# A change to a kernel

A Trainium2 kernel in raw Bass. Each change is traced through the code before it is run; then its result is given, and at the end why.

## The inputs

From the reference program:

~~~python
D_MODEL = 1024
BATCH = 1
SEQ = 1024
DEPTH = 1
CHUNK = 64
PLE_DIM = 256
EPS = 1e-6
LRU_WIDTH = D_MODEL // 2
LRU_BLOCKS = 8
LRU_BLOCK = LRU_WIDTH // LRU_BLOCKS
CONV_WIDTH = 4
LRU_C = 8.0
N_Q_HEADS = 8
N_KV_HEADS = 2
HEAD_DIM = 64
Q_GROUP = N_Q_HEADS // N_KV_HEADS
WINDOW = 128
WINDOW_CHUNKS = WINDOW // CHUNK
ATTN_WIDTH = N_Q_HEADS * HEAD_DIM
KV_WIDTH = N_KV_HEADS * HEAD_DIM
MIX_WIDTH = LRU_WIDTH + ATTN_WIDTH
IN_WIDTH = 2 * LRU_WIDTH + ATTN_WIDTH + 2 * KV_WIDTH
D_FF = 4 * D_MODEL
NEG_INF = -1e30
kernel_name = "hymba_rglru_swa_sink_alibi_block"
_drawn_inputs = setup_inputs
def setup_inputs(seed: int = 0) -> dict:
    key = jax.random.key(seed)
    ks = jax.random.split(key, 24)
    f32 = jnp.float32
    def nrm(k, shape, scale):
        return jax.random.normal(k, shape, f32) * scale
    def gain(k, shape):
        return 1.0 + 0.05 * jax.random.normal(k, shape, f32)
    a0 = jax.random.uniform(ks[10], (DEPTH, LRU_WIDTH), f32, 0.9, 0.999)
    base = a0 ** (1.0 / LRU_C)
    lam = jnp.log(base) - jnp.log1p(-base)
    return {
        "x": nrm(ks[0], (BATCH, SEQ, D_MODEL), 1.0),
        "p": nrm(ks[1], (DEPTH, BATCH, SEQ, PLE_DIM), 1.0),
        "g_mix": gain(ks[2], (DEPTH, D_MODEL)),
        "w_in": nrm(ks[3], (DEPTH, D_MODEL, IN_WIDTH), D_MODEL ** -0.5),
        "w_conv": nrm(ks[4], (DEPTH, CONV_WIDTH, LRU_WIDTH), CONV_WIDTH ** -0.5),
        "b_conv": nrm(ks[5], (DEPTH, LRU_WIDTH), 0.02),
        "w_lru_a": nrm(ks[6], (DEPTH, LRU_BLOCKS, LRU_BLOCK, LRU_BLOCK), LRU_BLOCK ** -0.5),
        "b_lru_a": nrm(ks[7], (DEPTH, LRU_WIDTH), 0.02),
        "w_lru_i": nrm(ks[8], (DEPTH, LRU_BLOCKS, LRU_BLOCK, LRU_BLOCK), LRU_BLOCK ** -0.5),
        "b_lru_i": nrm(ks[9], (DEPTH, LRU_WIDTH), 0.02),
        "lru_lambda": lam,
        "sinks": nrm(ks[11], (DEPTH, N_Q_HEADS), 0.5),
        "g_lru_out": gain(ks[12], (DEPTH, LRU_WIDTH)),
        "g_attn_out": gain(ks[13], (DEPTH, ATTN_WIDTH)),
        "w_out": nrm(ks[14], (DEPTH, MIX_WIDTH, D_MODEL), MIX_WIDTH ** -0.5),
        "g_ffn": gain(ks[15], (DEPTH, D_MODEL)),
        "w_ff1": nrm(ks[16], (DEPTH, D_MODEL, D_FF), D_MODEL ** -0.5),
        "w_ff2": nrm(ks[17], (DEPTH, D_FF, D_MODEL), D_FF ** -0.5),
        "g_ple": gain(ks[18], (DEPTH, D_MODEL)),
        "w_ple_gate": nrm(ks[19], (DEPTH, D_MODEL, D_MODEL), D_MODEL ** -0.5),
        "w_ple_proj": nrm(ks[20], (DEPTH, PLE_DIM, D_MODEL), PLE_DIM ** -0.5),
        "g_final": gain(ks[21], (D_MODEL,)),
    }
def setup_inputs(seed=0):
    import zlib
    import numpy as np
    out = dict(_drawn_inputs(seed))
    spreads = {}
    factors = {'b_lru_a': 21.369, 'b_lru_i': 8.0, 'g_ple': 25.929}
    for name, (base, spread) in spreads.items():
        noise = np.random.default_rng([zlib.crc32(name.encode()), seed]).standard_normal(out[name].shape)
        drawn = base * np.exp(spread * noise) if base else spread * noise
        out[name] = __import__('jax').numpy.asarray(drawn.astype(out[name].dtype))
    for name, factor in factors.items():
        out[name] = (out[name] * factor).astype(out[name].dtype)
    return out
~~~

## The kernel

This version passes the check below. Parts that the changes do not touch are left out, as marked.

~~~python
from contextlib import ExitStack
import numpy as np
import concourse.bass as bass
from concourse import mybir
F32 = mybir.dt.float32
F32R = mybir.dt.float32r
ALU = mybir.AluOpType
ACT = mybir.ActivationFunctionType
AX = mybir.AxisListType
P = 128
SEQ = 1024
D = 1024
KD = D // P
HALF = SEQ // 2
LRU = D // 2
LT = LRU // P
ATT = D // 2
HD = 64
NQ, NKV = 8, 2
CHUNK = 64
KVW = NKV * HD
IN_W = 2 * LRU + ATT + 2 * KVW
FF = 4 * D
PLE = 256
EPS = 1e-6
NEG_INF = -1e30
UNITS = SEQ // (2 * CHUNK)
PAD = CHUNK
PIECE = 2048
HP = PIECE // 2
QP = HP // 2
STAGES = 4
IN_PIECES = IN_W // 256
OUT_PIECES = 4
FF_BLOCK = 256
FF_BLOCKS = FF // FF_BLOCK
GATE_PIECES = D // 256
PARTS = ((0, HALF), (HALF, HALF // 2), (HALF + HALF // 2, HALF // 2))
LAST = len(PARTS) - 1
FF_FIRST = IN_PIECES + OUT_PIECES
GATE_FIRST = FF_FIRST + 2 * FF_BLOCKS
IN_GROUPS = 4 * IN_PIECES
L_GROUPS = 16
A_GROUPS = 16
L0 = IN_GROUPS
A0 = L0 + L_GROUPS
MAIN_GROUPS = A0 + A_GROUPS
IN_BANKS = 4
OUT_BANKS = 3
A_BANKS = (1, 2, 0, 3)
GATE_AT = [5, 9, 13, 17]
H_MIX, H_LRU, H_ATT, H_FFN, H_PLE = 0, 16, 24, 32, 48
SS_MIX, SS_LRU, SS_ATT, SS_FFN, SS_PLE, SS_FIN = 0, 2, 4, 6, 8, 10
SQ_TILES = [8, 8, 4, 4, 4, 4, 8, 8, 8, 8] + [KD] * len(PARTS)
SQ_BY = [sum(SQ_TILES[:n + 1]) for n in range(len(SQ_TILES))]
RING = 2
POOL_OUT, DVE_OUT = (6, 7), (0, 1, 2, 3, 4, 5)
OUT_AT = {14: ((0, 0), (1, 0)), 15: ((2, 0), (3, 0)), 16: ((4, 0),), 17: ((5, 0),), 18: ((6, 0),), 19: ((7, 0),),
          21: ((0, 1), (1, 1)), 22: ((2, 1), (3, 1), (4, 1)), 23: ((5, 1), (6, 1), (7, 1))}
LAST_STORES = (slice(0, 1), slice(1, 3), slice(6, 8), slice(3, 5), slice(5, 6))
RING_FREE = 2
VEC = {}
for _name, _n in (("g_mix", KD), ("w_conv", 4 * LT), ("b_conv", LT), ("b_lru_a", LT), ("b_lru_i", LT),
                  ("lru_lambda", LT), ("g_lru_out", LT), ("g_attn_out", LT), ("g_ffn", KD), ("g_ple", KD),
                  ("g_final", KD), ("sinks", 8)):
    VEC[_name] = slice(sum(v.stop - v.start for v in VEC.values()), sum(v.stop - v.start for v in VEC.values()) + _n)
NVEC = sum(v.stop - v.start for v in VEC.values())
def build(nc, x, p, vectors, gates_w, w_in, w_out, w_ff1, w_ff2, w_ple_gate, w_ple_proj, alibi, out):
    ctx = ExitStack()
    with ctx:
        KB = 1024
        base = -(-(nc.sbuf_base) // 32) * 32
        def at(name, offset, shape, dt=F32):
            return nc.alloc_sbuf_tensor_at(name, shape, dt, offset=base + offset)
        def sem(name):
            return ctx.enter_context(nc.semaphore(name))
        XT, HH, HL, WH, WL, ST = 0, 32 * KB, 64 * KB, 96 * KB, 112 * KB, 128 * KB
        T, Y, G, Q = 144 * KB, 160 * KB, 176 * KB, 192 * KB
        KV = 208 * KB
        xT = at("xT", XT, [P, KD, SEQ])
        h_hi = at("h_hi", HH, [P, KD, SEQ], F32R)
        h_lo = at("h_lo", HL, [P, KD, SEQ], F32R)
        w_hi = at("w_hi", WH, [P, 2, PIECE], F32R)
        w_lo = at("w_lo", WL, [P, 2, PIECE], F32R)
        stage = at("stage", ST, [P, STAGES, HP])
        gate_w = at("gate_w", Q, [P, 2, LT, P])
        sq = at("sq", T, [P, RING, HALF])
        acc = at("acc", T + 4 * KB, [P, SEQ])
        lru_r = at("lru_r", T, [P, SEQ])
        lru_i = at("lru_i", T + 4 * KB, [P, SEQ])
        lru_u = at("lru_u", T + 8 * KB, [P, SEQ])
        lru_x = at("lru_x", T + 12 * KB, [P, SEQ])
        yl = at("yl", Y, [P, LT, SEQ])
        gl = at("gl", G, [P, LT, SEQ])
        r_lru = at("r_lru", G + 4 * KB, [P, SEQ])
        qT = at("qT", Q, [P, SEQ // CHUNK, LT, CHUNK])
        kT = at("kT", KV, [P, PAD + SEQ])
        vT = at("vT", KV + 4 * (PAD + SEQ), [P, PAD + SEQ])
        v_win = at("v_win", T + 8 * KB, [P, SEQ // CHUNK, P])
        prob = at("prob", G, [P, 2, 1024])
        probT = at("probT", G + 8 * KB, [P, 1024])
        bias = at("bias", G + 12 * KB, [P, 512])
        scaled = at("scaled", T + 8 * KB, [P, 2, HALF])
        r_ffn = at("r_ffn", KV, [P, SEQ])
        u_hi = at("u_hi", Y, [P, 2, SEQ], F32R)
        u_lo = at("u_lo", Y + 8 * KB, [P, 2, SEQ], F32R)
        relu = at("relu", G, [P, 2, HALF])
        usq = at("usq", G + 4 * KB, [P, 2, HALF])
        pT = at("pT", G + 8 * KB, [P, 2, SEQ])
        pT_hi = at("pT_hi", T, [P, 2, SEQ], F32R)
        pT_lo = at("pT_lo", T + 8 * KB, [P, 2, SEQ], F32R)
        pw_hi = at("pw_hi", Q, [P, PIECE], F32R)
        pw_lo = at("pw_lo", Q + 8 * KB, [P, PIECE], F32R)
        gt = at("gt", G, [P, 2, HALF])
        r_fin = at("r_fin", KV, [P, SEQ])
        sq2 = at("sq2", G + 4 * KB, [P, RING, HALF])
        acc2 = at("acc2", KV + 4 * (PAD + SEQ), [P, SEQ])
        o_ring = at("o_ring", Y, [P, KD, HALF])
        at_byte = KV + 2 * 4 * (PAD + SEQ)
        small = {}
        for name, shape in (("r_mix", [P, SEQ]), ("ident", [P, P]), ("ones", [P, P]), ("vec", [P, NVEC]),
                            ("nsink", [P, 8]), ("eps", [P, 1]),
                            ("lam", [P, 6, LT]), ("nmax", [P, 2, 8]), ("smax", [P, 2, 8]),
                            ("esink", [P, 2, 8]), ("den", [P, 2, 8])):
            small[name] = at(name, at_byte, shape)
            at_byte += -(-4 * int(np.prod(shape[1:])) // 32) * 32
        r_mix, ident, ones, vec = (small[n] for n in ("r_mix", "ident", "ones", "vec"))
        nsink, eps, lam = (small[n] for n in ("nsink", "eps", "lam"))
        nmax, smax, esink, den = (small[n] for n in ("nmax", "smax", "esink", "den"))
        (v_mix, v_conv, v_bconv, v_ba, v_bi, v_lam, v_lru, v_att, v_ffn, v_ple, v_fin, sink) = (
            vec[:, VEC[n]] for n in VEC)
        c_tanh, c_exp = lam[:, 4, :], lam[:, 5, :]
        bank = [ctx.enter_context(nc.psum_tensor(f"bank{i}", [P, HALF], F32)) for i in range(8)]
        x_in = [sem(f"x_in{i}") for i in range(8)]
        stage_in = [sem(f"stage_in{i}") for i in range(STAGES)]
        vec_in, gatew_in, bias_in, p_in = sem("vec_in"), sem("gatew_in"), sem("bias_in"), sem("p_in")
        first_w_in, first_x_in, last_done = sem("first_w_in"), sem("first_x_in"), sem("last_done")
        first_high, first_low = sem("first_high"), sem("first_low")
        out_ready = [sem(f"out_ready{k}") for k in range(KD)]
        out_done = [sem(f"out_done{pair}") for pair in range(KD // 2)]
        consts, w_split, sq_used, p_ready, pool_chain = (
            sem(n) for n in ("consts", "w_split", "sq_used", "p_ready", "pool_chain"))
        main_done, gates_done, ss_done, vt_done, s_done, pt_done, o_done, ff1_done, ff2_done, gate_done, ple_done = (
            sem(n) for n in ("main_done", "gates_done", "ss_done", "vt_done", "s_done", "pt_done", "o_done",
                             "ff1_done", "ff2_done", "gate_done", "ple_done"))
        w_high, h_high, sq_done, rms_done, lam_exp, gates_sig, lru_tanh, lru_exp, lru_root = (
            sem(n) for n in ("w_high", "h_high", "sq_done", "rms_done", "lam_exp", "gates_sig", "lru_tanh",
                             "lru_exp", "lru_root"))
        gelu_done, vt_read, exp_done, pt0_read, u_high, pp_high, gate_sig, x_scaled = (
            sem(n) for n in ("gelu_done", "vt_read", "exp_done", "pt0_read", "u_high", "pp_high", "gate_sig",
                             "x_scaled"))
        dve_chain, lam_abs, lam_ready, h_ready, main_free, conv_done, lru_m2, state_done = (
            sem(n) for n in ("dve_chain", "lam_abs", "lam_ready", "h_ready", "main_free", "conv_done", "lru_m2",
                             "state_done"))
        y_done, y_normed, s_read, max_done, den_done, pt1_read, o_read, pads_ready = (
            sem(n) for n in ("y_done", "y_normed", "s_read", "max_done", "den_done", "pt1_read", "o_read",
                             "pads_ready"))
        relu_done, u_sq, u_ready, y_added, pp_ready, gate_scaled, x_gated, fin_ready = (
            sem(n) for n in ("relu_done", "u_sq", "u_ready", "y_added", "pp_ready", "gate_scaled", "x_gated",
                             "fin_ready"))
        def half(hf):
            return slice(hf * HALF, (hf + 1) * HALF)
        def ffn_number(k, hf):
            return H_FFN + 8 * (k // 4) + 4 * hf + k % 4
        def q_tile(j, hf):
            return qT[:, hf * 8:(hf + 1) * 8, j, :]
        def by_chunk(ap):
            return ap.rearrange("p (c q) -> p c q", q=CHUNK)
        def slot(n):
            return (n - (n > GATE_FIRST)) % 2
        def main_bank(g):
            if g < L0:
                return bank[g % IN_BANKS], g - IN_BANKS if g >= IN_BANKS else None
            if g < A0:
                i = (g - L0) % OUT_BANKS
                if g - L0 < OUT_BANKS:
                    return bank[i], max(q for q in range(L0) if q % IN_BANKS == i)
                return bank[i], g - OUT_BANKS
            i = A_BANKS[(g - A0) % 4]
            if g - A0 < 4:
                return bank[i], max(q for q in range(L0, A0) if (q - L0) % OUT_BANKS == i) if i < OUT_BANKS else None
            return bank[i], g - 4
        def piece_free(eng, n):
            if n < IN_PIECES:
                eng.wait_ge(main_done, 4 * (n + 1))
            else:
                eng.wait_ge(main_done, IN_GROUPS + 8 * (n - IN_PIECES + 1))
        def tokens(part):
            return slice(PARTS[part][0], sum(PARTS[part]))
        def span(n):
            return (half(n % 2), HALF) if n < SS_FIN else (tokens(n - SS_FIN), PARTS[n - SS_FIN][1])
        def ring_tile(ring, q):
            return ring[:, q % RING, :] if q < SQ_BY[SS_FIN] else ring[:, q % RING, 0:PARTS[LAST][1]]
        def result(k, part):
            first, width = PARTS[part]
            return o_ring[:, k, first % HALF:first % HALF + width]
        def add_square(eng, n, i, ring, total):
            q = SQ_BY[n] - SQ_TILES[n] + i
            if n >= 2 and i == 0:
                eng.wait_ge(ss_done, n - 1)
            eng.wait_ge(sq_done, q + 1)
            if q >= 1:
                eng.wait_ge(sq_used, q)
            dst, src = total[:, span(n)[0]], ring_tile(ring, q)
            if i == 0:
                eng.tensor_copy(dst, src).then_inc(sq_used, 1)
            else:
                eng.tensor_tensor(dst, dst, src, ALU.add).then_inc(sq_used, 1)
        block = ctx.enter_context(nc.Block())
        @block.sync
        def _(sp):
            def load_x(i):
                hf, k = i // 4, 2 * (i % 4)
                sp.dma_start(xT[:, k:k + 2, half(hf)], x.rearrange("(k p) t -> p k t", p=P)[:, k:k + 2, half(hf)]
                             ).then_inc(x_in[i], 16)
            def load_half(s, src):
                if s >= STAGES:
                    sp.wait_ge(w_split, s - STAGES + 1)
                sp.dma_start(stage[:, s % STAGES, :], src).then_inc(stage_in[s % STAGES], 16)
            def load_piece(n, w, i):
                for h in range(2):
                    load_half(2 * n + h, w[i, h])
            sp.dma_start(stage[:, 0, 0:QP], w_in[0, 0, :, 0:QP]).then_inc(first_w_in, 16)
            sp.dma_start(vec[:, :], vectors).then_inc(vec_in, 16)
            sp.dma_start(xT[:, 0, half(0)], x[0:P, half(0)]).then_inc(first_x_in, 16)
            sp.dma_start(stage[:, 0, QP:HP], w_in[0, 0, :, QP:HP]).then_inc(stage_in[0], 16)
            sp.dma_start(xT[:, 1, half(0)], x[P:2 * P, half(0)]).then_inc(x_in[0], 16)
            load_x(1)
            load_half(1, w_in[0, 1])
            load_x(2)
            for i in range(3, 8):
                load_x(i)
            for n in range(1, IN_PIECES):
                load_piece(n, w_in, n)
                if n == 1:
                    sp.dma_start(gate_w[:, :, :, :], gates_w).then_inc(gatew_in, 16)
            load_piece(IN_PIECES, w_out, 0)
            sp.wait_ge(y_done, LT)
            sp.dma_start(bias[:, :], alibi).then_inc(bias_in, 16)
            for i in range(1, OUT_PIECES):
                load_piece(IN_PIECES + i, w_out, i)
            with sp.Fori(0, FF_BLOCKS) as b:
                for i in range(4):
                    s0 = 2 * FF_FIRST + i
                    sp.wait_ge(w_split, 4 * b + (s0 - STAGES + 1))
                    sp.dma_start(stage[:, s0 % STAGES, :], (w_ff1 if i < 2 else w_ff2)[b, i % 2]
                                 ).then_inc(stage_in[s0 % STAGES], 16)
            for i in range(1 + GATE_PIECES * len(PARTS)):
                if i == 1:
                    load_piece(GATE_FIRST + i, w_ple_proj, 0)
                else:
                    load_piece(GATE_FIRST + i, w_ple_gate, (0 if i == 0 else i - 1) % GATE_PIECES)
            out_tiles = out.rearrange("(k p) t -> p k t", p=P)
            for part in range(LAST):
                for pair in range(KD // 2):
                    k = 2 * pair
                    sp.wait_ge(out_ready[k], part + 1)
                    sp.wait_ge(out_ready[k + 1], part + 1)
                    sp.dma_start(out_tiles[:, k:k + 2, tokens(part)], result(slice(k, k + 2), part)
                                 ).then_inc(out_done[pair], 16)
            for run in LAST_STORES:
                for k in range(run.start, run.stop):
                    sp.wait_ge(out_ready[k], LAST + 1)
                sp.dma_start(out_tiles[:, run, tokens(LAST)], result(run, LAST)).then_inc(last_done, 16)
            for pair in range(KD // 2):
                sp.wait_ge(out_done[pair], 16 * LAST)
            sp.wait_ge(last_done, 16 * len(LAST_STORES))
        @block.gpsimd
        def _(pool):
            pool.memset(ident[:, :], 0.0).then_inc(pool_chain, 1)
            pool.memset(ones[:, :], 1.0).then_inc(consts, 1)
            pool.memset(eps[:, :], EPS).then_inc(consts, 1)
            pool.wait_ge(pool_chain, 1)
            pool.affine_select(out=ident[:, :], in_=ident[:, :], compare_op=ALU.not_equal, fill=1.0,
                               base=0, pattern=[[-1, P]], channel_multiplier=1).then_inc(consts, 1)
            def low(s, dst=None):
                n = s // 2
                pool.wait_ge(w_high, s + 1)
                o = (s % 2) * HP
                lo, hi = (w_lo[:, slot(n), o:o + HP], w_hi[:, slot(n), o:o + HP]) if dst is None else dst
                pool.tensor_tensor(lo, stage[:, s % STAGES, :], hi, ALU.subtract).then_inc(w_split, 1)
            def sums(n, ring, total):
                for i in range(SQ_TILES[n]):
                    add_square(pool, n, i, ring, total)
            def probs(u):
                pool.wait_ge(den_done, u + 1)
                e = prob[:, u % 2, :].rearrange("p (b k) -> p b k", k=P)
                pool.tensor_tensor(e, e, den[:, u % 2, :].unsqueeze(2).to_broadcast([P, 8, P]),
                                   ALU.mult).then_inc(p_ready, 1)
            pool.wait_ge(w_split, 1)
            low(1)
            for i in range(2, KD):
                add_square(pool, SS_MIX + 1, i, sq, acc)
            for n in range(2, IN_PIECES):
                low(2 * n)
                low(2 * n + 1)
                if n == 5:
                    sums(SS_LRU, sq, acc)
                    sums(SS_LRU + 1, sq, acc)
            low(2 * 7)
            low(2 * 7 + 1)
            probs(0)
            probs(1)
            low(2 * 8)
            low(2 * 8 + 1)
            for p_ in range(8):
# ... lines 307 to 346 left out
        def _(pe):
            def passes(o, whi, wlo, hh, hl, first, last):
                pe.matmul(o, whi, hh, start=first, stop=False)
                pe.matmul(o, whi, hl, start=False, stop=False)
                return pe.matmul(o, wlo, hh, start=False, stop=last)
# ... lines 352 to 385 left out
            def sum_rows(n, total, b):
                pe.wait_ge(sq_used, SQ_BY[n])
                if n >= 1:
                    pe.wait_ge(rms_done, n)
                tok, width = span(n)
                pe.matmul(bank[b][:, 0:width], ones[:, :], total[:, tok], start=True, stop=True
                          ).then_inc(ss_done, 1)
            def gates(j):
                pe.wait_ge(gatew_in, 16)
                pe.wait_ge(conv_done, j + 1)
                for hf in range(2):
                    for i in range(2):
                        b = 4 + 2 * hf + i
                        if j >= 1:
                            pe.wait_ge(gates_sig, 4 * (j - 1) + 2 * hf + i + 1)
                        else:
                            pe.wait_ge(rms_done, SS_MIX + 2)
                        pe.matmul(bank[b][:, :], gate_w[:, i, j, :], lru_x[:, half(hf)], start=True, stop=True
                                  ).then_inc(gates_done, 1)
            def turn_v(i):
                pe.wait_ge(main_free, 4 * 4 + 4)
                pe.wait_ge(pads_ready, 2)
                if i >= 2:
                    pe.wait_ge(vt_read, i - 1)
                else:
                    pe.wait_ge(gates_sig, 16)
                for c in range(4 * i, 4 * i + 4):
                    last = pe.transpose(bank[6 + i % 2][:, (c % 4) * P:(c % 4 + 1) * P],
                                        vT[:, c * CHUNK:c * CHUNK + P], ident[:, :])
                last.then_inc(vt_done, 1)
            def scores(u):
                pe.wait_ge(main_free, IN_GROUPS - (0 if u >= UNITS // 2 else 2))
                for g in range(NKV):
                    if u >= 1:
                        pe.wait_ge(s_read, 2 * (u - 1) + g + 1)
                    else:
                        pe.wait_ge(rms_done, SS_LRU + 2)
                    r = slice(g * HD, (g + 1) * HD)
                    for cp in range(2):
# ... lines 425 to 430 left out
            def turn_p(u):
                pe.wait_ge(p_ready, u + 1)
                for g in range(NKV):
                    if u >= 1:
                        pe.wait_ge(pt0_read if g == 0 else pt1_read, u)
                    else:
                        pe.wait_ge(vt_read, 4)
                    for i in range(4):
                        last = pe.transpose(bank[6 + g][:, i * P:(i + 1) * P],
                                            prob[:, u % 2, (4 * g + i) * P:(4 * g + i + 1) * P], ident[:, :])
                    last.then_inc(pt_done, 1)
# ... lines 442 to 460 left out
            for g in range(4, IN_GROUPS):
# ... lines 462 to 465 left out
                if g in (22, 23):
                    sum_rows(SS_LRU + g - 22, acc, 5)
                if 21 <= g < 25:
                    turn_v(g - 21)
# ... lines 470 to 494 left out
            def ff1(b, hf, m):
                j = 2 * hf + m
                if j == 0:
                    pe.wait_ge(w_split, 4 * b + 2 * (FF_FIRST + 1))
                pe.wait_ge(relu_done, 4 * b + (j + 1))
                for k in range(KD):
                    c = k * 256 + m * P
                    hh, hl = h_hi[:, k, half(hf)], h_lo[:, k, half(hf)]
                    last = passes(bank[j][:, :], w_hi[:, n1, c:c + P], w_lo[:, n1, c:c + P], hh, hl,
                                  k == 0, k == KD - 1)
                last.then_inc(ff1_done, 1)
# ... lines 506 to 583 left out
        def _(act):
            def high(s, dst=None):
                n = s // 2
                act.wait_ge(stage_in[s % STAGES], stage_count(s))
                o = (s % 2) * HP
                hi = w_hi[:, slot(n), o:o + HP] if dst is None else dst
                act.activation(hi, stage[:, s % STAGES, :], ACT.Copy).then_inc(w_high, 1)
            def stage_count(s):
                return 16 * (s // STAGES + 1)
            def split_high(i, src, scale, k, hf):
                dst = h_hi[:, k, half(hf)]
                if H_ATT <= i < H_FFN:
                    dst = by_chunk(dst)
                if scale is None:
                    act.activation(dst, src, ACT.Copy).then_inc(h_high, 1)
                else:
                    act.activation(dst, src, ACT.Copy, scale=scale).then_inc(h_high, 1)
            def square(q, ring, src):
                if q >= RING:
                    act.wait_ge(sq_used, q - RING + 1)
                dst = ring_tile(ring, q)
                if SQ_BY[SS_LRU + 1] <= q < SQ_BY[SS_ATT + 1]:
                    dst = by_chunk(dst)
                act.activation(dst, src, ACT.Square).then_inc(sq_done, 1)
            def root(n, b, dst, width):
                act.wait_ge(ss_done, n + 1)
                tok, cols = span(n)
                act.activation(dst[:, tok], bank[b][:, 0:cols], ACT.Sqrt, bias=eps[:, 0:1],
                               scale=1.0 / width).then_inc(rms_done, 1)
# ... lines 613 to 625 left out
                        act.wait_ge(stage_in[0], 16)
                        act.activation(w_hi[:, 0, QP:HP], stage[:, 0, QP:HP], ACT.Copy).then_inc(w_high, 1)
                    if hf == 0 and k == 2:
                        high(1)
                    if hf == 1 and k == 3:
                        root(SS_MIX, 7, r_mix, D)
            root(SS_MIX + 1, 7, r_mix, D)
            act.wait_ge(w_high, 4)
            act.wait_ge(lam_abs, 1)
            act.activation(lam[:, 1, :], lam[:, 0, :], ACT.Exp, scale=-1.0).then_inc(lam_exp, 1)
            def lru_gates(j):
                if j >= 1:
                    act.wait_ge(state_done, j)
                for hf in range(2):
                    for i, (dst, bv) in enumerate(((lru_r, v_ba), (lru_i, v_bi))):
                        act.wait_ge(gates_done, 4 * j + 2 * hf + i + 1)
                        act.activation(dst[:, half(hf)], bank[4 + 2 * hf + i][:, :], ACT.Sigmoid,
                                       bias=bv[:, j:j + 1]).then_inc(gates_sig, 1)
                act.wait_ge(lam_ready, 1)
                act.wait_ge(gates_sig, 4 * j + 4)
                act.activation(lru_u[:, :], lru_r[:, :], ACT.Tanh, scale=c_tanh[:, j:j + 1]).then_inc(lru_tanh, 1)
                act.wait_ge(lru_tanh, j + 1)
                act.activation(lru_r[:, :], lru_r[:, :], ACT.Exp, scale=c_exp[:, j:j + 1]).then_inc(lru_exp, 1)
            for g in range(IN_GROUPS):
                P_, r = g // 4, g % 4
                if r == 0 and P_ >= 1:
                    n = P_ + 1
                    piece_free(act, n - 2)
                    high(2 * n)
                    high(2 * n + 1)
                if g in GATE_AT:
                    lru_gates(GATE_AT.index(g))
                if g - 1 in GATE_AT:
                    j = GATE_AT.index(g - 1)
                    act.wait_ge(lru_m2, j + 1)
                    act.activation(lru_u[:, :], lru_u[:, :], ACT.Sqrt).then_inc(lru_root, 1)
                if g in (15, 18):
                    for j in (2 * (g == 18), 2 * (g == 18) + 1):
                        act.wait_ge(main_free, 12 if g == 15 else 16)
                        act.activation(gl[:, j, :], gl[:, j, :], ACT.Gelu_apprx_tanh).then_inc(gelu_done, 1)
                if g in (20, 21):
                    hf = g - 20
                    act.wait_ge(state_done, LT)
                    for j in range(LT):
                        act.wait_ge(y_done, j + 1)
                        square(SQ_BY[SS_LRU + hf] - 4 + j, sq, yl[:, j, half(hf)])
                if g in (22, 23):
                    root(SS_LRU + g - 22, 5, r_lru, LRU)
                if 21 <= g < 25:
                    i = g - 21
                    act.wait_ge(vt_done, i + 1)
                    act.wait_ge(state_done, LT)
                    act.activation(v_win[:, 4 * i:4 * i + 4, :], bank[6 + i % 2][:, :].rearrange(
                        "p (c d) -> p c d", d=P), ACT.Copy).then_inc(vt_read, 1)
            def exps(u):
                act.wait_ge(max_done, u + 1)
                for i in range(8):
                    e = prob[:, u % 2, i * P:(i + 1) * P]
                    act.activation(e, e, ACT.Exp, bias=nmax[:, u % 2, i:i + 1],
                                   accum_out=den[:, u % 2, i:i + 1]).then_inc(exp_done, 1)
                act.activation(esink[:, u % 2, :], smax[:, u % 2, :], ACT.Exp).then_inc(exp_done, 1)
            def lru_high(hf):
                act.wait_ge(main_done, IN_GROUPS - 2 + 2 * hf)
                for j in range(LT):
                    act.wait_ge(y_normed, 4 * hf + j + 1)
                    split_high(H_LRU + 4 * hf + j, yl[:, j, half(hf)], None, j, hf)
            lru_high(0)
            exps(0)
            lru_high(1)
            exps(1)
            piece_free(act, 6)
            high(2 * 8)
            high(2 * 8 + 1)
            for u in range(UNITS):
                act.wait_ge(pt_done, 2 * u + 1)
                if u >= 1:
                    act.wait_ge(o_done, u)
                act.activation(probT[:, 0:512], bank[6][:, :], ACT.Copy).then_inc(pt0_read, 1)
                if u == 4:
                    piece_free(act, 7)
                    high(2 * 9)
                    high(2 * 9 + 1)
                if u + 2 < UNITS:
                    exps(u + 2)
                if u in (5, 6):
                    for j in (2 * (u - 5), 2 * (u - 5) + 1):
                        split_high(H_ATT + j, q_tile(j, 0), v_att[:, j:j + 1], LT + j, 0)
                        square(SQ_BY[SS_ATT] - 4 + j, sq, q_tile(j, 0))
            root(SS_ATT, 4, r_mix, ATT)
            act.wait_ge(o_read, UNITS)
            for j in range(LT):
                split_high(H_ATT + 4 + j, q_tile(j, 1), v_att[:, j:j + 1], LT + j, 1)
            for j in range(LT):
                square(SQ_BY[SS_ATT + 1] - 4 + j, sq, q_tile(j, 1))
            piece_free(act, 8)
            high(2 * 10)
            high(2 * 10 + 1)
            root(SS_ATT + 1, 5, r_mix, ATT)
            act.dma_start(pT[:, :, :], p.rearrange("(k q) t -> q k t", q=P)).then_inc(p_in, 16)
            def ffn_high(k, hf):
                act.wait_ge(main_free, A0 + 8 * (k // 4) + 4 * hf + k % 4 + 1)
                if k == 0:
                    act.wait_ge(main_done, A0)
                if k == 4:
                    act.wait_ge(main_done, MAIN_GROUPS - 4 + 4 * hf)
                split_high(ffn_number(k, hf), xT[:, k, half(hf)], v_ffn[:, k:k + 1], k, hf)
            def ffn_square(k, hf):
                act.wait_ge(main_free, A0 + 8 * (k // 4) + 4 * hf + k % 4 + 1)
                square(SQ_BY[SS_FFN + hf] - 8 + k, sq, xT[:, k, half(hf)])
            for k in range(4):
                ffn_square(k, 0)
                ffn_high(k, 0)
            piece_free(act, 9)
            high(2 * FF_FIRST)
            high(2 * FF_FIRST + 1)
            for k in range(4):
                ffn_high(k, 1)
            for k in range(4, KD):
                ffn_square(k, 0)
                ffn_high(k, 0)
            for k in range(4):
                ffn_square(k, 1)
            root(SS_FFN, 7, r_ffn, D)
            for k in range(4, KD):
                ffn_high(k, 1)
                ffn_square(k, 1)
            def ff_high(b, i):
                s0 = 2 * FF_FIRST + 2 + i
                n0, o = s0 // 2, (s0 % 2) * HP
                act.wait_ge(stage_in[s0 % STAGES], 16 * b + stage_count(s0))
                act.activation(w_hi[:, n0 % 2, o:o + HP], stage[:, s0 % STAGES, :], ACT.Copy).then_inc(w_high, 1)
            def ff_block(b, first):
                act.wait_ge(y_added, 16 * b + 4)
                ff_high(b, 0)
                ff_high(b, 1)
                for j in range(4):
                    hf, m = j // 2, j % 2
                    if first and j == 2:
                        root(SS_FFN + 1, 7, r_ffn, D)
                    act.wait_ge(relu_done, 4 * b + (4 + j + 1))
                    act.activation(u_hi[:, m, half(hf)], relu[:, j % 2, :], ACT.Square).then_inc(u_high, 1)
                ff_high(b, 2)
                ff_high(b, 3)
# ... lines 769 to 775 left out
            def ple_high(hf):
                for k in range(KD):
                    act.wait_ge(y_added, 4 + 16 * (FF_BLOCKS - 1) + KD * hf + k + 1)
                    split_high(H_PLE + KD * hf + k, xT[:, k, half(hf)], v_ple[:, k:k + 1], k, hf)
                    square(SQ_BY[SS_PLE + hf] - 8 + k, sq2, xT[:, k, half(hf)])
            def project_high():
                s0 = 2 * (GATE_FIRST + 1)
                for s in (s0, s0 + 1):
                    high(s, pw_hi[:, (s % 2) * HP:(s % 2 + 1) * HP])
            def gate_high(n):
                high(2 * n)
                high(2 * n + 1)
# ... lines 788 to 793 left out
            def sigmoid(q):
                act.wait_ge(gate_scaled, q + 1)
                g = gt[:, q % 2, 0:PARTS[q // KD][1]]
                act.activation(g, g, ACT.Sigmoid).then_inc(gate_sig, 1)
            def final_square(q):
                act.wait_ge(x_gated, 2 * (q + 1))
                square(SQ_BY[SS_FIN - 1] + q, sq2, xT[:, q % KD, tokens(q // KD)])
            def final_scale(k):
                act.wait_ge(sq_done, SQ_BY[SS_FIN + LAST - 1] + k + 1)
                x_k = xT[:, k, tokens(LAST)]
                act.activation(x_k, x_k, ACT.Copy, scale=v_fin[:, k:k + 1]).then_inc(x_scaled, 1)
# ... lines 805 to 822 left out
        def _(dve):
            chained = [0]
            def link(ins):
                chained[0] += 1
                ins.then_inc(dve_chain, 1)
                dve.wait_ge(dve_chain, chained[0])
            def split_low(i, src, scale, k, hf):
                dve.wait_ge(h_high, i + 1)
                o, hi = h_lo[:, k, half(hf)], h_hi[:, k, half(hf)]
                if H_ATT <= i < H_FFN:
                    o, hi = by_chunk(o), by_chunk(hi)
                if scale is None:
                    dve.tensor_tensor(o, src, hi, ALU.subtract).then_inc(h_ready, 1)
                else:
                    dve.scalar_tensor_tensor(out=o, in0=src, scalar=scale, in1=hi, op0=ALU.mult,
                                             op1=ALU.subtract).then_inc(h_ready, 1)
            def invert(n, dst):
                dve.wait_ge(rms_done, n + 1)
                link(dve.reciprocal(dst[:, span(n)[0]], dst[:, span(n)[0]]))
            def evac(g):
                n, hf, m = g // 4, (g % 4) // 2, g % 2
                dve.wait_ge(main_done, g + 1)
                if n < 2:
                    dst = yl[:, 2 * n + m, half(hf)]
                elif n < 4:
                    dst = gl[:, 2 * (n - 2) + m, half(hf)]
                elif n == 4:
                    dst = (kT, vT)[m][:, PAD + hf * HALF:PAD + (hf + 1) * HALF]
                else:
                    dst = q_tile(2 * (n - 5) + m, hf)
                src, r = main_bank(g)[0][:, :], r_mix[:, half(hf)]
                if n >= 5:
                    src, r = by_chunk(src), by_chunk(r)
                dve.tensor_tensor(dst, src, r, ALU.mult).then_inc(main_free, 1)
# ... lines 857 to 877 left out
                link(dve.tensor_scalar(lru_x[:, :], yl[:, j, :], v_conv[:, 12 + j:13 + j], v_bconv[:, j:j + 1],
                                       ALU.mult, ALU.add))
                for s in (1, 2, 3):
                    c = 4 * (3 - s) + j
                    ins = dve.scalar_tensor_tensor(out=lru_x[:, s:], in0=yl[:, j, 0:SEQ - s],
                                                   scalar=v_conv[:, c:c + 1], in1=lru_x[:, s:],
                                                   op0=ALU.mult, op1=ALU.add)
                    if s < 3:
                        link(ins)
                    else:
                        ins.then_inc(conv_done, 1)
            def decays(j):
                dve.wait_ge(lru_exp, j + 1)
                link(dve.scalar_tensor_tensor(out=lru_u[:, :], in0=lru_r[:, :], scalar=1.0, in1=lru_u[:, :],
                                              op0=ALU.add, op1=ALU.mult))
                link(dve.tensor_scalar(lru_r[:, :], lru_u[:, :], -1.0, 1.0, ALU.mult, ALU.add))
                link(dve.scalar_tensor_tensor(out=lru_u[:, :], in0=lru_r[:, :], scalar=1.0, in1=lru_u[:, :],
                                              op0=ALU.add, op1=ALU.mult))
                dve.tensor_scalar(lru_u[:, :], lru_u[:, :], 1e-34, None, ALU.max).then_inc(lru_m2, 1)
                dve.wait_ge(conv_done, j + 1)
                link(dve.tensor_tensor(lru_x[:, :], lru_i[:, :], lru_x[:, :], ALU.mult))
            def states(j):
                dve.wait_ge(lru_root, j + 1)
                link(dve.tensor_tensor(lru_x[:, :], lru_x[:, :], lru_u[:, :], ALU.mult))
                dve.tensor_tensor_scan(yl[:, j, :], lru_r[:, :], lru_x[:, :], 0.0, ALU.mult, ALU.add
                                       ).then_inc(state_done, 1)
            dve.memset(kT[:, 0:PAD], 0.0).then_inc(pads_ready, 1)
            dve.memset(vT[:, 0:PAD], 0.0).then_inc(pads_ready, 1)
            dve.wait_ge(first_high, 1)
            dve.tensor_tensor(w_lo[:, 0, 0:QP], stage[:, 0, 0:QP], w_hi[:, 0, 0:QP], ALU.subtract
                              ).then_inc(first_low, 1)
            dve.wait_ge(vec_in, 16)
            for k in range(KD):
                split_low(H_MIX + k, xT[:, k, half(0)], v_mix[:, k:k + 1], k, 0)
                add_square(dve, SS_MIX, k, sq, acc)
                if k == 0:
                    dve.wait_ge(w_high, 1)
                    dve.tensor_tensor(w_lo[:, 0, QP:HP], stage[:, 0, QP:HP], w_hi[:, 0, QP:HP], ALU.subtract
                                      ).then_inc(w_split, 1)
            dve.scalar_tensor_tensor(out=lam[:, 0, :], in0=v_lam, scalar=-1.0, in1=v_lam, op0=ALU.mult,
                                     op1=ALU.max).then_inc(lam_abs, 1)
            link(dve.tensor_scalar(nsink[:, :], sink, -1.0, None, ALU.mult))
            for k in range(KD):
                split_low(H_MIX + KD + k, xT[:, k, half(1)], v_mix[:, k:k + 1], k, 1)
                if k < 2:
                    add_square(dve, SS_MIX + 1, k, sq, acc)
                if k in (2, 3):
                    w_k = [w[:, 1, (k - 2) * HP:(k - 1) * HP] for w in (w_hi, w_lo)]
                    dve.wait_ge(stage_in[k], 16)
                    dve.wait_ge(w_high, k)
                    dve.wait_ge(w_split, k)
                    dve.tensor_copy(w_k[0], stage[:, k, :]).then_inc(w_high, 1)
                    dve.wait_ge(w_high, k + 1)
                    dve.tensor_tensor(w_k[1], stage[:, k, :], w_k[0], ALU.subtract).then_inc(w_split, 1)
                if k == 7:
                    invert(SS_MIX, r_mix)
            evac(0)
            evac(1)
            invert(SS_MIX + 1, r_mix)
            evac(2)
            evac(3)
            conv(0)
            decay()
            def multiply_y(j):
                dve.wait_ge(gelu_done, j + 1)
                dve.wait_ge(state_done, j + 1)
                dve.tensor_tensor(yl[:, j, :], yl[:, j, :], gl[:, j, :], ALU.mult).then_inc(y_done, 1)
            def norm_y(hf):
                invert(SS_LRU + hf, r_lru)
                for j in range(LT):
                    dve.wait_ge(sq_done, SQ_BY[SS_LRU + hf] - 3 + j)
                    dve.scalar_tensor_tensor(out=yl[:, j, half(hf)], in0=yl[:, j, half(hf)],
                                             scalar=v_lru[:, j:j + 1], in1=r_lru[:, half(hf)],
                                             op0=ALU.mult, op1=ALU.mult).then_inc(y_normed, 1)
            def low_y(hf):
                for j in range(LT):
                    dve.wait_ge(y_normed, 4 * hf + j + 1)
                    split_low(H_LRU + 4 * hf + j, yl[:, j, half(hf)], None, j, hf)
            def softmax_front(u):
                if u >= 2:
                    dve.wait_ge(pt_done, 2 * (u - 1))
                s = prob[:, u % 2, :]
                for g in range(NKV):
                    dve.wait_ge(s_done, 2 * u + g + 1)
                    dve.scalar_tensor_tensor(
                        out=s[:, g * 512:(g + 1) * 512].rearrange("p (c k) -> p c k", c=2),
                        in0=bank[4 + g][:, :].rearrange("p (c k) -> p c k", c=2), scalar=HD ** -0.5,
                        in1=bias[:, g * 256:(g + 1) * 256].unsqueeze(1).to_broadcast([P, 2, 256]),
                        op0=ALU.mult, op1=ALU.add).then_inc(s_read, 1)
                dve.wait_ge(s_read, 2 * u + 2)
                blocks = s.rearrange("p (b k) -> p b k", k=P)
                if u == 0:
                    for g in range(NKV):
                        link(dve.memset(s[:, g * 512:g * 512 + 256].rearrange("p (a k) -> p a k", a=2)[:, :, 0:PAD],
                                        NEG_INF))
                nm, sm = nmax[:, u % 2, :], smax[:, u % 2, :]
                link(dve.tensor_reduce(nm, blocks, AX.X, ALU.max))
                link(dve.scalar_tensor_tensor(out=nm, in0=nm, scalar=-1.0, in1=nsink[:, :], op0=ALU.mult,
                                              op1=ALU.min))
                dve.tensor_tensor(sm, sink, nm, ALU.add).then_inc(max_done, 1)
            def softmax_sum(u):
                dve.wait_ge(exp_done, 9 * (u + 1))
                d = den[:, u % 2, :]
                link(dve.tensor_tensor(d, d, esink[:, u % 2, :], ALU.add))
                dve.reciprocal(d, d).then_inc(den_done, 1)
            def read_o(u):
                dve.wait_ge(o_done, u + 1)
                dve.tensor_copy(qT[:, 2 * u:2 * u + 2, :, :],
                                bank[3][:, :].rearrange("p (c j q) -> p c j q", c=2, q=CHUNK)).then_inc(o_read, 1)
            def add_l(g):
                n, hf, m = g // 8, (g % 8) // 4, g % 4
                dve.wait_ge(main_done, L0 + g + 1)
                dst = xT[:, 4 * n + m, half(hf)]
                dve.tensor_tensor(dst, main_bank(L0 + g)[0][:, :], dst, ALU.add).then_inc(main_free, 1)
            for g in range(4, IN_GROUPS - 2):
                if g + 1 in GATE_AT[1:]:
                    conv(GATE_AT.index(g + 1))
                evac(g)
                if g - 1 in GATE_AT:
                    decays(GATE_AT.index(g - 1))
                if g - 2 in GATE_AT:
                    states(GATE_AT.index(g - 2))
                if g == 17:
                    multiply_y(0)
                    multiply_y(1)
                if g == 20:
                    multiply_y(2)
                    multiply_y(3)
                if g == 24:
                    norm_y(0)
            low_y(0)
            dve.wait_ge(bias_in, 16)
            dve.wait_ge(y_done, LT)
            softmax_front(0)
            norm_y(1)
            softmax_sum(0)
            softmax_front(1)
            evac(IN_GROUPS - 2)
            evac(IN_GROUPS - 1)
            low_y(1)
            for u in range(UNITS):
                if u >= 1:
                    read_o(u - 1)
                if u + 1 < UNITS:
                    softmax_sum(u + 1)
                add_l(2 * u)
                dve.wait_ge(pt_done, 2 * u + 2)
                if u >= 1:
                    dve.wait_ge(o_done, u)
                dve.tensor_copy(probT[:, 512:1024], bank[7][:, :]).then_inc(pt1_read, 1)
                if u + 2 < UNITS:
                    softmax_front(u + 2)
                add_l(2 * u + 1)
                if u == 6:
                    for j in range(LT):
                        split_low(H_ATT + j, q_tile(j, 0), v_att[:, j:j + 1], LT + j, 0)
                        add_square(dve, SS_ATT, j, sq, acc)
            invert(SS_ATT, r_mix)
            read_o(UNITS - 1)
            for j in range(LT):
                split_low(H_ATT + 4 + j, q_tile(j, 1), v_att[:, j:j + 1], LT + j, 1)
            def add_a(g):
                n, hf, m = g // 8, (g % 8) // 4, g % 4
                dve.wait_ge(main_done, A0 + g + 1)
                s = scaled[:, g % 2, :]
                link(dve.tensor_tensor(s, main_bank(A0 + g)[0][:, :], r_mix[:, half(hf)], ALU.mult))
                dst = xT[:, 4 * n + m, half(hf)]
                dve.tensor_tensor(dst, dst, s, ALU.add).then_inc(main_free, 1)
            def ffn_low(k, hf):
                split_low(ffn_number(k, hf), xT[:, k, half(hf)], v_ffn[:, k:k + 1], k, hf)
            add_a(0)
            for j in range(LT):
                add_square(dve, SS_ATT + 1, j, sq, acc)
            for g in range(1, 4):
                add_a(g)
            invert(SS_ATT + 1, r_mix)
            for g in range(4, A_GROUPS):
                if g < 8:
                    ffn_low(g - 4, 0)
                elif g < 12:
                    ffn_low(g - 8, 1)
                else:
                    ffn_low(g - 8, 0)
                add_a(g)
            for k in range(4, KD):
                ffn_low(k, 1)
            invert(SS_FFN, r_ffn)
            dve.sem_inc(u_sq, RING_FREE)
            dve.sem_inc(u_ready, RING_FREE)
            dve.sem_inc(u_high, RING_FREE)
            def hidden(b, j):
                hf, m = j // 2, j % 2
                dve.wait_ge(ff1_done, 4 * b + (j + 1))
                dve.wait_ge(u_high, 4 * b + (j - 1 + RING_FREE))
                dve.wait_ge(u_sq, 4 * b + (j - 1 + RING_FREE))
                dve.scalar_tensor_tensor(out=relu[:, j % 2, :], in0=bank[j][:, :], scalar=0.0,
                                         in1=r_ffn[:, half(hf)], op0=ALU.max, op1=ALU.mult).then_inc(relu_done, 1)
                dve.wait_ge(relu_done, 4 * b + (4 + j + 1))
                dve.wait_ge(u_ready, 4 * b + (j - 1 + RING_FREE))
                dve.tensor_tensor(usq[:, j % 2, :], relu[:, j % 2, :], relu[:, j % 2, :], ALU.mult
                                  ).then_inc(u_sq, 1)
                dve.wait_ge(u_sq, 4 * b + (RING_FREE + j + 1))
                dve.wait_ge(u_high, 4 * b + (RING_FREE + j + 1))
                dve.tensor_tensor(u_lo[:, m, half(hf)], usq[:, j % 2, :], u_hi[:, m, half(hf)],
                                  ALU.subtract).then_inc(u_ready, 1)
            def add_ff(b, q):
                hf, m = q // KD, q % KD
                dve.wait_ge(ff2_done, 16 * b + (q + 1))
                dst = xT[:, m, half(hf)]
                dve.tensor_tensor(dst, bank[4 + q % 4][:, :], dst, ALU.add).then_inc(y_added, 1)
            for j in range(4):
                if j == 2:
                    invert(SS_FFN + 1, r_ffn)
                hidden(0, j)
            for q in range(16):
# ... lines 1093 to 1106 left out
            for q in range(16):
                add_ff(FF_BLOCKS - 1, q)
                if q >= KD:
                    k = q - KD
                    split_low(H_PLE + k, xT[:, k, half(0)], v_ple[:, k:k + 1], k, 0)
            invert(SS_PLE, r_mix)
            def gate_scale(q):
                part, width = q // KD, PARTS[q // KD][1]
                dve.wait_ge(gate_done, q + 1)
                if q >= 2:
                    dve.wait_ge(x_gated, 2 * (q - 1))
                dve.tensor_tensor(gt[:, q % 2, 0:width], bank[q % 2][:, 0:width], r_mix[:, tokens(part)], ALU.mult
                                  ).then_inc(gate_scaled, 1)
            def gate_add(q):
                width, x_q = PARTS[q // KD][1], xT[:, q % KD, tokens(q // KD)]
                g = gt[:, q % 2, 0:width]
                dve.wait_ge(gate_sig, q + 1)
                dve.wait_ge(ple_done, q + 1)
                dve.tensor_tensor(g, bank[2 + q % 2][:, 0:width], g, ALU.mult).then_inc(x_gated, 1)
                dve.wait_ge(x_gated, 2 * q + 1)
                dve.tensor_tensor(x_q, x_q, g, ALU.add).then_inc(x_gated, 1)
            def out_tile(k, part):
                if part > 0:
                    dve.wait_ge(out_done[k // 2], 16)
                dve.scalar_tensor_tensor(out=result(k, part), in0=xT[:, k, tokens(part)], scalar=v_fin[:, k:k + 1],
                                         in1=r_fin[:, tokens(part)], op0=ALU.mult, op1=ALU.mult
                                         ).then_inc(out_ready[k], 1)
            for q in range(len(PARTS) * KD):
# ... lines 1135 to 1142 left out
                if k == 5:
                    invert(SS_PLE + 1 + part, r_mix if part == 0 else r_fin)
                for i, before in OUT_AT.get(q, ()):
                    out_tile(i, before)
# ... lines 1147 to 1155 left out
def kernel(**inputs):
# ... lines 1157 to 1159 left out
    def pieces(w, kt):
        rows, cols = w.shape
        c = PIECE // kt
        w = w.reshape(rows // (kt * P), 2, kt // 2, P, cols // c, c)
        return np.ascontiguousarray(w.transpose(0, 4, 1, 3, 2, 5).reshape(-1, 2, P, HP))
# ... lines 1165 to 1193 left out
    dist = np.abs(CHUNK + np.tile(np.arange(CHUNK), 2)[:, None] - np.arange(2 * CHUNK)[None, :])
# ... lines 1195 to 1197 left out
    args = {n: nc.dram_tensor(f"in_{n}", a.shape, mybir.dt.from_np(a.dtype), kind="ExternalInput").ap()
            for n, a in arrays.items()}
    out = nc.dram_tensor("out_x", (D, SEQ), F32, kind="ExternalOutput").ap()
# ... lines 1201 to 1204 left out
~~~

## The check

Each version is built for the chip and then run in the instruction-level simulator with its race detector on. The run must end, and the outputs must be finite and agree with the reference within bounds. A version can fail by a data race, a semaphore race, a deadlock, NaN or inf, wrong values, a read of memory that it has not written, or a refusal by the build. The simulator fills memory that was never written with NaN and refuses most reads of bytes that still belong to an earlier tile.

## Change 1, to the kernel above

~~~diff
--- before.py
+++ after.py
@@ -691,8 +691,8 @@
                     split_high(H_LRU + 4 * hf + j, yl[:, j, half(hf)], None, j, hf)
             lru_high(0)
             exps(0)
+            exps(1)
             lru_high(1)
-            exps(1)
             piece_free(act, 6)
             high(2 * 8)
             high(2 * 8 + 1)
@@ -943,7 +943,6 @@
                 dve.wait_ge(state_done, j + 1)
                 dve.tensor_tensor(yl[:, j, :], yl[:, j, :], gl[:, j, :], ALU.mult).then_inc(y_done, 1)
             def norm_y(hf):
-                invert(SS_LRU + hf, r_lru)
                 for j in range(LT):
                     dve.wait_ge(sq_done, SQ_BY[SS_LRU + hf] - 3 + j)
                     dve.scalar_tensor_tensor(out=yl[:, j, half(hf)], in0=yl[:, j, half(hf)],
@@ -1004,14 +1003,16 @@
                     multiply_y(2)
                     multiply_y(3)
                 if g == 24:
+                    invert(SS_LRU, r_lru)
                     norm_y(0)
             low_y(0)
             dve.wait_ge(bias_in, 16)
             dve.wait_ge(y_done, LT)
             softmax_front(0)
-            norm_y(1)
+            invert(SS_LRU + 1, r_lru)
             softmax_sum(0)
             softmax_front(1)
+            norm_y(1)
             evac(IN_GROUPS - 2)
             evac(IN_GROUPS - 1)
             low_y(1)
~~~

### Trace

1. Hunks.
 - ACT: `exps(1)` moves above `lru_high(1)`. Touches `prob` slot 1, `nmax`, `den`, `esink`, `exp_done`, `max_done`, and `main_done`/`y_normed` waits.
 - `norm_y`: loses its `invert(SS_LRU + hf, r_lru)`.
 - DVE main loop at g == 24: `invert(SS_LRU, r_lru)` is called just before `norm_y(0)`.
 - DVE after `softmax_front(0)`: `invert(SS_LRU + 1, r_lru)` stands where `norm_y(1)` stood, and `norm_y(1)` now follows `softmax_front(1)`. Touches `r_lru`, `yl`, `y_normed`.

2. ACT order: can `exps(1)` placed before `lru_high(1)` deadlock? IN_W = 1024 + 512 + 256 = 1792, so IN_PIECES = 7 and IN_GROUPS = 28. `exps(1)` waits `max_done` 2, raised at the end of `softmax_front(1)`. Before that, DVE needs `rms_done` for SS_LRU + 1 (ACT's `root` at g = 23, already past), `exp_done` 9 from `exps(0)`, and `s_done` 3 and 4. `exps(0)` comes earlier on ACT. None of these needs `lru_high(1)`. The PE's `scores(1)` needs `s_read` up to 2 and `main_free` 26, and g = 0 to 25 have been evacuated by then; the placement of the `scores` calls is in left-out lines, but the DVE position of `softmax_front(1)` relative to both last `evac` calls is unchanged. No cycle appears in the printed lines.

3. `lru_high(1)` then waits `main_done` 28 and `y_normed` 5 to 8. DVE issues `norm_y(1)` before `evac(26)`, without waiting for ACT beyond squares already done. `low_y(1)` comes later and waits on `h_high`. The counts of `exp_done` stay 9 and 18 in order, and `y_normed` still counts half 0 and then half 1. This closes.

4. The g == 24 call: `invert(SS_LRU, r_lru)` followed by `norm_y(0)` is the same sequence as before. `invert` uses `link`, so its reciprocal has completed before the reads. No change.

5. Does `r_lru` live until the moved `norm_y(1)`? `r_lru = at("r_lru", G + 4 * KB, [P, SEQ])` covers G + 4096 to G + 8191. `prob = at("prob", G, [P, 2, 1024])` gives slot 0 G to G + 4095 and slot 1 G + 4096 to G + 8191. Slot 1 is byte for byte `r_lru`. `softmax_front(0)` uses slot 0 only, so the inversion after it is safe.
 `softmax_front(1)` has u % 2 = 1. For g = 1 it writes `s[:, 512:1024]`, G + 6144 to G + 8191, which is exactly `r_lru[:, half(1)]`. It waits for `s_read` 4 and goes on to the maxima, so the writes have completed. `norm_y(1)` then takes `in1=r_lru[:, half(hf)]` and gets the biased scores of unit 1 in place of the reciprocals. The values are finite but wrong.

6. Is anything else writing there at that time? `softmax_front(1)` ends with `dve.tensor_tensor(sm, sink, nm, ALU.add).then_inc(max_done, 1)`, giving 2. ACT's `exps(1)` waits `max_done` 2 and writes `prob[:, 1, i*P:(i+1)*P]` in place; i = 4 to 7 covers elements 512 to 1023, the same bytes. DVE meanwhile runs four `scalar_tensor_tensor` instructions reading those 512 elements.
 Does a wait keep ACT back? Its waits before `exps(1)` are those of `lru_high(0)` (`y_normed` up to 4) and `exps(0)`; neither concerns `y_normed` 5 to 8. Does a wait keep DVE back? `norm_y(1)` waits only `sq_done`, met by squares of g = 21. `exp_done` 18 is awaited only in `softmax_sum(1)`, after `norm_y(1)`. So the ACT writes and DVE reads are unordered. The Trainium skill's architecture page says engines run in parallel and synchronize only through semaphores, and that unsynced access to the same memory is a hazard.

7. Does the timing overlap too? Each DVE read covers 512 fp32 elements, two-source and at 1×, so four take roughly a few microseconds. The ACT exponentials of 128 elements start at the same signal, and i = 4 falls within that stretch. The conflict is real in time as well as in the order graph.

8. Remaining: `norm_y(1)` writes `yl`, read by `lru_high(1)` after `y_normed`. `probs(1)` on Pool waits `den_done` 2, which comes after `norm_y(1)` on DVE. Neither adds an earlier fault. No new operand or tile raises a legality question.

9. Ranking: the unordered ACT write against the DVE read of `r_lru[:, half(1)]` exists on every schedule and is met during the run. The overwritten reciprocals also give wrong values, but these show only at the final comparison. The forecast is a data race on the bytes shared by `prob` slot 1 and `r_lru`.

Verdict before the run: it fails with a data race (chance of passing: 2 in 100).

### Result

The version read memory that it had not written, or went out of bounds.

~~~text
RuntimeError: Attempt to read data for sbuf tensor r_lru_64 (id: 21) accessed memory that's potentially conflicting with
  - prob_69 (line 74, 
~~~

## Trying a fix

Step 5 found this: the message, cut after "line 74,", names `r_lru_64` as read and `prob_69` as conflicting. A repair needs reciprocals that outlive `softmax_front(1)`; `G + 8 * KB` is free between `multiply_y(2)` and the first `probT` write, and keeps the new order.

~~~diff
--- before.py
+++ after.py
@@ -93,5 +93,5 @@
         yl = at("yl", Y, [P, LT, SEQ])
         gl = at("gl", G, [P, LT, SEQ])
-        r_lru = at("r_lru", G + 4 * KB, [P, SEQ])
+        r_lru = at("r_lru", G + 8 * KB, [P, SEQ])
         qT = at("qT", Q, [P, SEQ // CHUNK, LT, CHUNK])
         kT = at("kT", KV, [P, PAD + SEQ])
~~~

The 4 KB now lie clear of both `prob` slots and end where `bias` begins. ACT has waited for `y_done` 4 before `root` overwrites `gl[:, 2, :]`. Both engines wait for `y_normed` 8, in `lru_high(1)` and `low_y(1)`, before writing `probT`, so the reads are finished. The remaining risk is an order in left-out PE or Pool lines that the refusal hid; it seems small, since the printed counts still close. Chance of passing: 93 in 100.

The patched version passed the check.

The run confirms that moving `r_lru` to `G + 8 * KB` ends the refusal, and that no order in left-out PE or Pool lines, the risk the forecast guessed at, fails the check; the patched version was not run on a chip. The patch cures the fault, adds no wait and keeps the whole change. `G + 12 * KB` would also need a later `bias` load, since `bias` starts there.

## Why change 1 failed

The deciding rule comes from the check: most reads of bytes that still belong to an earlier tile are refused. The refusal does not name the instruction; the first `scalar_tensor_tensor` of `norm_y(1)` is the likely reader. Before the change, `norm_y(1)` ran ahead of `softmax_front(1)`, so the reciprocals were used before the scores replaced them.

A chip would be harmed (not run): by the code, the reciprocals are overwritten with scores before use.

The trace in hindsight. Step 5 found the cause. Step 9 went wrong: it said that the wrong values "show only at the final comparison" and ranked the race first. The check says that most reads of bytes still belonging to an earlier tile are refused, as this one was, so the fault is met at the read itself.

The printed order suggests that it also comes sooner, though no wait fixes the timing. The j = 0 instruction of `norm_y(1)` already reads half 1, while ACT reaches those bytes only at i = 4 of `exps(1)`.

The race of step 6 is a real second fault of the failing version, since no printed wait orders `exps(1)` with `norm_y(1)`; the run stopped without reporting it. The patched version lacks it, because `r_lru` no longer shares bytes with `prob`. Step 7's "few microseconds" is about 2.8 if the Trainium skill's VectorE formula for an fp32 `tensor_tensor` add is applied to the four instructions; the overlap it claims was not measured.

To carry over. When a read is moved past a write by another named buffer, compare both byte ranges; if the bytes were already overwritten in program order and a wait shows that write complete, as `s_read` 4 does here, expect this checker's refusal at most such reads, before the value comparison and before any race that is met later.
